# A change to a kernel

A Trainium2 kernel in raw Bass. Each change is traced through the code before it is run; then its result is given, and at the end why.

## The inputs

From the reference program:

~~~python
D_MODEL = 1024
BATCH = 1
SEQ = 128
DEPTH = 4
DEC_BATCH = 1
DEC_SEQ = 1024
PAST_LEN = 128
GRID_W = 64
N_MIXERS = 3
D_INNER = D_MODEL
RMS_EPS = 1e-6
RWKV_HEAD = 64
RWKV_HEADS = D_INNER // RWKV_HEAD
DECAY_LORA = 64
ICL_LORA = 64
GN_EPS = 64e-5
HEAD_DIM = 64
N_HEADS = D_INNER // HEAD_DIM
KV_HEADS = 4
Q_PER_KV = N_HEADS // KV_HEADS
ROPE_FREQS = HEAD_DIM // 4
ROPE_BASE = 10000.0
Q_BLOCK = 128
ATTN_IN_COLS = (N_HEADS + 2 * KV_HEADS) * HEAD_DIM + D_INNER
CONV_W = 3
N_LAYERS_A = (DEPTH + 2) // 3
N_LAYERS_B = (DEPTH + 1) // 3
N_LAYERS_C = DEPTH // 3
kernel_name = 'hybrid_rwkv7_gqa_shortconv_diffusion_step'
~~~

## The kernel

This version passes the check below. Parts that the changes do not touch are left out, as marked.

~~~python
from contextlib import ExitStack
import math
import numpy as np
import concourse.bass as bass
from concourse import mybir
from concourse.alu_op_type import AluOpType as ALU
ACT = mybir.ActivationFunctionType
F32 = mybir.dt.float32
P = 128
D = 1024
NB = D // P
CTX = 128
LAT = 1024
T = CTX + LAT
# ... lines 15 to 18 left out
HD = 64
# ... lines 20 to 22 left out
LEVELS = 7
# ... lines 24 to 26 left out
R_SW, R_A, R_R, R_K, R_KK, R_V = range(6)
class Core:
    pass
def build(nc, io, layers=(0, 1, 2, 3)):
# ... lines 31 to 37 left out
    with ctx:
# ... lines 39 to 44 left out
        g.ident = sb("ident", [P, P])
# ... lines 46 to 51 left out
        g.ps = ctx.enter_context(nc.psum_tensor("ps", [P, 8, 512], F32))
# ... lines 53 to 74 left out
    at = 0
# ... lines 76 to 83 left out
    at = chan_layout()[name] + i
# ... lines 85 to 102 left out
def phase_start(nc, g):
    io = g.io
    c = chan_layout()
    with ExitStack() as ctx:
        sem = Sems(nc, ctx)
# ... lines 108 to 112 left out
        at = 2 * wsz
        rows = g.arena[0:2, at:at + 3072]
# ... lines 115 to 194 left out
def phase_prenorm(nc, g, layer):
# ... lines 196 to 200 left out
    with ExitStack() as ctx:
        sem = Sems(nc, ctx)
# ... lines 203 to 231 left out
def load_slabs(sp, g, first, count, slab_in, proj_done, n0=0):
    def one(n, s, free=True):
        if free:
            sp.wait_ge(proj_done, n - WSLOTS + 1)
        src = g.io["w"][bass.ds(first - n0 + n, 1)].rearrange("o p k -> (o p) k")
# ... lines 237 to 257 left out
def project(pe, g, rhs, count, n0, slab_in, evacuated, proj_done):
    def one(n, u):
        s = (n0 + u) % WSLOTS
        bank = 3 * ((n0 + u) % 2)
# ... lines 262 to 285 left out
    at = 2 * (W_RWKV + NB)
# ... lines 287 to 290 left out
def phase_rwkv_project(nc, g, layer, j):
# ... lines 292 to 294 left out
    with ExitStack() as ctx:
        sem = Sems(nc, ctx)
# ... lines 297 to 313 left out
        def _(act):
            for m in range(4):
                arr = (A_R, A_K, A_V, A_G)[m]
                for b in range(NB):
# ... lines 318 to 324 left out
                    dst = g.scan_in[b::NB, arr].rearrange("t p n -> p t n")
# ... lines 326 to 354 left out
def phase_rwkv_lora(nc, g, j):
# ... lines 356 to 362 left out
    with ExitStack() as ctx:
        sem = Sems(nc, ctx)
        up_in, up_mm, up_sb, kc_ok, sq_ok, norm_mm, root_ok, clamp_ok, inv_ok, kk_ok = sem(
# ... lines 366 to 411 left out
        def _(act):
            for b in range(NB):
# ... lines 414 to 427 left out
                if b >= 2:
                    act.wait_ge(clamp_ok, b - 1)
                    act.wait_ge(inv_ok, b - 1)
# ... lines 431 to 434 left out
        def _(dve):
# ... lines 436 to 445 left out
            for b in range(NB):
# ... lines 447 to 449 left out
                nc.vector.tensor_scalar(root[b % 2], root[b % 2], 1e-12, None, ALU.max).then_inc(clamp_ok, 1)
                dve.wait_ge(clamp_ok, b + 1)
                if b >= 2:
                    dve.wait_ge(kk_stored[b % 2], 16 * (b // 2))
                nc.vector.reciprocal(inv[b % 2], root[b % 2]).then_inc(inv_ok, 1)
                dve.wait_ge(inv_ok, b + 1)
# ... lines 456 to 462 stand in the diff
    def take(*shape):
        n = int(np.prod(shape))
        ap = g.arena[:, at[0]:at[0] + n]
        at[0] += n
        assert at[0] <= 4 * NB * T
        names = "abcd"[:len(shape)]
        if len(shape) == 1:
            return ap
# ... lines 471 to 477 stand in the diff
    cum, d1, d0, kd, bb, eA, eR, eB = [take(4, P) for _ in range(8)]
# ... lines 479 to 486 stand in the diff
    hout = [stage[:, 1536 + i * 256:1792 + i * 256].rearrange("p (a b) -> p a b", a=4) for i in range(2)]
    def mask(name):
        return masks[:, MASKS[name]].rearrange("p (o d) n -> p o d n", o=1).to_broadcast([P, 2, 2, P])
    def sd(ap):
# ... lines 491 to 499 stand in the diff
    with ExitStack() as ctx:
# ... lines 501 to 509 stand in the diff
        block = ctx.enter_context(nc.Block())
        def each_pair(eng, fn):
            for q in range(6):
                fn(q, q % 2, q // 2)
            with eng.Fori(3, PAIRS // 2 - 1) as i:
                for p in range(2):
                    fn(2 * i + p, p, i)
            for q in range(PAIRS - 2, PAIRS):
                fn(q, q % 2, q // 2)
        known = lambda q: isinstance(q, int)
        @block.sync
        def _(sp):
            sp.dma_start(masks, io["masks"]).then_inc(const_in, 16)
            sp.dma_start(reset, io["reset"]).then_inc(const_in, 16)
            sp.dma_start(g.state[0:NB], io["state_in"][j]).then_inc(init_in, 16)
            def load_raw(q, p, i):
                for s in range(2):
                    n = 2 * q + s
                    back = (NB - 1 - n) if known(q) and q < CTX_PAIRS else ((NT + 1) * NB - 1) - n
                    f = lambda a0, a1, m: g.scan_in[bass.ds(m, 1), a0:a1].rearrange("o a p t -> p (o a) t")
                    sp.dma_start(raw[p][:, 0:6, 2 * s, :], f(A_SW0, A_V + 1, n)).then_inc(raw_in[p], 16)
                    sp.dma_start(raw[p][:, 2:6, 2 * s + 1, :], f(A_R, A_V + 1, back)).then_inc(raw_in[p], 16)
                    sp.dma_start(raw[p][:, 0:2, 2 * s + 1, :], f(A_SW1, A_A1 + 1, back)).then_inc(raw_in[p], 16)
                sp.dma_start(ka[p], io["ka"][j][bass.ds(q, 1)].rearrange("o p n -> (o p) n")).then_inc(raw_in[p], 16)
            load_raw(0, 0, 0)
            def pair(q, p, i):
                if not known(q) or q + 1 < PAIRS:
                    if not known(q) or q >= 1:
                        sp.wait_ge(tok_mm, 3 * q)
# ... lines 539 to 545 stand in the diff
                    sp.wait_ge(init_in, 16)
                    for_slot = 2 * q - NB
                    sp.dma_start(hin[p].rearrange("p (s d) n -> p s d n", s=2),
                                 g.state[bass.ds(for_slot, 2)].rearrange("s p d n -> p s d n")).then_inc(hin_in[p], 16)
# ... lines 550 to 646 stand in the diff
            chain_state(c, p)
            chain_y(c, p)
        @block.scalar
# ... lines 650 to 718 stand in the diff
                flat = lambda a: a.rearrange("p a n -> p (a n)")
                V.tensor_tensor_scan(flat(cum), reset, raw[p][:, R_SW].rearrange("p a n -> p (a n)"), 0.0, op0=ALU.mult, op1=ALU.add).then_inc(scan_ok, 1)
                dve.wait_ge(scan_ok, q + 1)
# ... lines 722 to 813 stand in the diff
            def prep(q, p):
# ... lines 815 to 823 stand in the diff
                    prep(q + 1, 1 - p)
            each_pair(pool, pair)
def phase_rwkv_finish(nc, g, j):
    og = g.big[0]
    load = [g.big[1], g.big[2]]
    YF, YB, RR, KK_, VV, GG, A0, A1 = range(8)
# ... lines 830 to 834 left out
    V, A = nc.vector, nc.scalar
    with ExitStack() as ctx:
        sem = Sems(nc, ctx)
        y_ok, mean_mm, yc_ok, sq_ok, var_mm, root_ok, inv_ok, yn_ok, ya_ok, as_ok, t_ok, kd_ok, p_ok, bonus_mm, bonus_ok, y2_ok, sig_ok, silu_ok, out_ok = sem(
            "y_ok", "mean_mm", "yc_ok", "sq_ok", "var_mm", "root_ok", "inv_ok", "yn_ok", "ya_ok", "as_ok", "t_ok", "kd_ok", "p_ok", "bonus_mm",
            "bonus_ok", "y2_ok", "sig_ok", "silu_ok", "out_ok")
        in_ = [sem(f"block_in{i}") for i in range(2)]
        block = ctx.enter_context(nc.Block())
        @block.sync
        def _(sp):
            for b in range(NB):
                if b >= 2:
                    sp.wait_ge(out_ok, b - 1)
                dst = lambda i: load[b % 2][:, i, :].rearrange("p (t n) -> p t n", n=P)
                sp.dma_start(dst(YF), g.scan_y[b::NB, :, 0].rearrange("t p n -> p t n")).then_inc(in_[b % 2], 16)
                sp.dma_start(dst(YB)[:, 0], g.scan_y[NB - 1 - b, :, 1]).then_inc(in_[b % 2], 16)
                for i in range(1, NT):
                    sp.dma_start(dst(YB)[:, i], g.scan_y[NB * (NT - i) + NB - 1 - b, :, 1]).then_inc(in_[b % 2], 16)
                for i, a in ((RR, A_R), (KK_, A_K), (VV, A_V), (GG, A_G), (A0, A_A0), (A1, A_A1)):
                    sp.dma_start(dst(i), g.scan_in[b::NB, a].rearrange("t p n -> p t n")).then_inc(in_[b % 2], 16)
        @block.tensor
        def _(pe):
            def heads(src, banks, done):
                for c in range(CH):
                    mm = pe.matmul(g.ps[:, banks + c, 0:CW] if banks < 6 else g.ps[:, 6, 0:CW], g.head_ones[:, :],
                                   src[:, c * CW:(c + 1) * CW], start=True, stop=True)
                mm.then_inc(done, 1)
            for b in range(NB):
                pe.wait_ge(y_ok, b + 1)
# ... lines 864 to 873 left out
        def _(act):
            for b in range(NB):
# ... lines 876 to 879 left out
                A.activation(sig, load[b % 2][:, GG, :], ACT.Sigmoid).then_inc(sig_ok, 1)
# ... lines 881 to 883 left out
                A.activation(sq, yy, ACT.Square).then_inc(sq_ok, 1)
                act.wait_ge(var_mm, b + 1)
                if b:
                    act.wait_ge(inv_ok, b)
                A.activation(as3(root), slot_view(g.ps[:, 0:3, :]), ACT.Sqrt, bias=g.eps[:, 0:1], scale=1.0 / HD).then_inc(root_ok, 1)
        @block.vector
        def _(dve):
            for b in range(NB):
# ... lines 892 to 895 left out
                V.tensor_tensor(yy, ld[:, YF, :], ld[:, YB, :], op=ALU.add).then_inc(y_ok, 1)
                dve.wait_ge(as_ok, b + 1)
                V.tensor_scalar(asum[b % 2], asum[b % 2], -2.0, ch(g, "k_a", 8 * j + b), ALU.add, ALU.mult).then_inc(t_ok, 1)
                dve.wait_ge(t_ok, b + 1)
                V.scalar_tensor_tensor(asum[b % 2], asum[b % 2], 2.0, ld[:, KK_, :], op0=ALU.add, op1=ALU.mult).then_inc(kd_ok, 1)
# ... lines 901 to 903 left out
                V.scalar_tensor_tensor(as3(yy), slot_view(g.ps[:, 0:3, :]), -1.0 / HD, as3(yy), op0=ALU.mult, op1=ALU.add).then_inc(yc_ok, 1)
# ... lines 905 to 940 left out
def phase_attention_project(nc, g):
# ... lines 942 to 946 left out
    V, A = nc.vector, nc.scalar
    QK = NB + 2
    with ExitStack() as ctx:
        sem = Sems(nc, ctx)
        v_in, tab_in, ctx_in, v_mm, v_ok, out_st, proj_done, sq_ok, norm_mm, rot_mm, ms_ok, root_ok, inv_ok, c_ok, s_ok, t_ok, q_ok, sig_ok, silu_ok, qw_ok = sem(
# ... lines 952 to 1059 left out
def phase_attention(nc, g):
    q, sg = g.big[1], g.big[2]
    keys, vals, _, _, _ = attn_memory(g)
# ... lines 1063 to 1068 left out
    V, A = nc.vector, nc.scalar
    SCALE = HD ** -0.5
    UNITS = 2 * NT
    rows = [slice(0, HD), slice(HD, P)]
    with ExitStack() as ctx:
        sem = Sems(nc, ctx)
        zero_ok, qz_ok, sc_mm, max_ok, bias_ok, exp_ok, rinv_ok, p_ok, tr_mm, tr_ok, pv_mm, o_ok = sem(
# ... lines 1076 to 1095 left out
        def _(pe):
# ... lines 1097 to 1111 left out
            def values(b, kv, u):
# ... lines 1113 to 1117 left out
                for m, (k0, kn) in enumerate(batches(t)):
                    bk = 6 + (batch_at(u) + m) % 2
# ... lines 1120 to 1150 left out
        def _(act):
            def head(b, u):
# ... lines 1153 to 1157 left out
                src = g.ps[:, 3 * s, 0:P] if t == 0 else slot_view(g.ps[:, 3 * s:3 * s + 3, :])
                dst = prob[s][:, 0:P] if t == 0 else as3(prob[s])
                A.activation(dst, src, ACT.Exp, bias=bias[s], scale=SCALE, accum_out=rsum[s]).then_inc(exp_ok, 1)
            def tail(b, u):
                t, s = u // 2, u % 2
                bt = BATCHES * b + batch_at(u)
                for m, (k0, kn) in enumerate(batches(t)):
                    act.wait_ge(tr_mm, bt + m + 1)
                    bk = 6 + (batch_at(u) + m) % 2
# ... lines 1167 to 1222 left out
def phase_conv(nc, g):
# ... lines 1224 to 1226 left out
    V, A = nc.vector, nc.scalar
    with ExitStack() as ctx:
        sem = Sems(nc, ctx)
        proj_done, evacuated, c_ok, u_ok, w1_ok, w0_ok, w2_ok, b_ok, sig_ok, silu_ok, out_ok = sem(
# ... lines 1231 to 1263 left out
        def _(dve):
            for b in range(NB):
# ... lines 1266 to 1275 left out
                for i, (_, a0, a1) in enumerate(token_ranges()):
                    V.scalar_tensor_tensor(cv[:, a0:a1 - 1], uu[:, a0 + 1:a1], w(2), cv[:, a0:a1 - 1], op0=ALU.mult, op1=ALU.add).then_inc(w2_ok, 1)
                dve.wait_ge(w2_ok, 2 * b + 2)
                V.tensor_copy(g.flag[:, 2:3], g.flag[:, 1:2]).then_inc(u_ok, 1)
# ... lines 1280 to 1285 left out
                dve.wait_ge(u_ok, b + 1)
                V.tensor_tensor(og[:, b, :], cv, gg, op=ALU.mult).then_inc(silu_ok, 1)
                dve.wait_ge(silu_ok, b + 1)
def residual(nc, g, ada, tmp, b, x_ok):
    for c, a0, a1 in token_ranges():
        nc.vector.scalar_tensor_tensor(g.x[:, b, a0:a1], tmp[:, b, a0:a1], ada[:, 16 + b, c:c + 1], g.x[:, b, a0:a1],
                                       op0=ALU.mult, op1=ALU.add).then_inc(x_ok, 1)
def phase_output(nc, g, layer):
# ... lines 1294 to 1302 left out
    V, A = nc.vector, nc.scalar
    with ExitStack() as ctx:
        sem = Sems(nc, ctx)
        proj_done, evacuated, sq_ok, sq_used, ms_ok, root_ok, rstd_ok, tmp_ok, x_ok = sem(
            "proj_done", "evacuated", "sq_ok", "sq_used", "ms_ok", "root_ok", "rstd_ok", "tmp_ok", "x_ok")
        slab_in = [sem(f"slab_in{i}") for i in range(WSLOTS)]
# ... lines 1309 to 1318 left out
        def _(act):
            for b in range(NB):
                act.wait_ge(proj_done, b + 1)
                A.copy(as3(m[:, b, :]), slot_view(g.ps[:, 3 * (b % 2):3 * (b % 2) + 3, :])).then_inc(evacuated, 1)
            act.wait_ge(evacuated, NB)
            for b in range(NB):
                if b >= 2:
                    act.wait_ge(sq_used, b - 1)
                A.activation(sq[b % 2], m[:, b, :], ACT.Square).then_inc(sq_ok, 1)
            act.wait_ge(ms_ok, 1)
            A.activation(root, ms, ACT.Sqrt).then_inc(root_ok, 1)
        @block.vector
        def _(dve):
            dve.wait_ge(sq_used, NB)
            V.tensor_scalar(as3(ms), slot_view(g.ps[:, 0:3, :]), 1.0 / D, RMS_EPS, ALU.mult, ALU.add).then_inc(ms_ok, 1)
# ... lines 1334 to 1352 left out
def constants():
    t = np.arange(P)
    row, col = t[:, None], t[None, :]
    out = {}
    masks = np.zeros((P, len(MASKS), 2, P), np.float32)
    def put(name, fwd, bwd):
        masks[:, MASKS[name], 0] = fwd
        masks[:, MASKS[name], 1] = bwd
    put("strict", row < col, row > col)
    put("incl", row <= col, row >= col)
# ... lines 1363 to 1371 stand in the diff
    reset[:, :, 0] = 0
    out["reset"] = reset.reshape(P, 4 * P)
    out["ident"] = np.eye(P, dtype=np.float32)
    out["ones"] = np.ones((P, P), np.float32)
    out["head_ones"] = (row // HD == col // HD).astype(np.float32)
    f = HD // 4
# ... lines 1378 to 1380 left out
    d = np.arange(P) % HD
# ... lines 1382 to 1392 left out
def columns(v):
    return np.asarray(v).reshape(-1, P).T
# ... lines 1395 to 1397 left out
def layout(i):
# ... lines 1399 to 1401 left out
    io["x"] = x.T.reshape(NB, P, T).transpose(1, 0, 2)
# ... lines 1403 to 1412 left out
    cols = np.concatenate([np.arange(h * HD, (h + 1) * HD) for h in order])
# ... lines 1414 to 1419 left out
    w += [slabs(wi[:, cols]), slabs(wi[:, D:D + 256]), slabs(wi[:, D + 512:][:, cols]), slabs(f["attn_w_out"][0][cols])]
# ... lines 1421 to 1424 left out
    for a, n in enumerate(("rwkv_decay2", "rwkv_icl2")):
# ... lines 1426 to 1431 left out
    st = f["state_rwkv"][0].transpose(0, 1, 2, 4, 3).reshape(2, 2, NB, P, HD)
    io["state_in"] = np.stack([st[:, 0], st[:, 1, ::-1]], 3)
    ka = f["rwkv_k_a"].reshape(2, NB, P)
    both = np.stack([ka, ka[:, ::-1]], -1)
    both = np.tile(both.reshape(2, 4, 2, P, 2), (1, NT, 1, 1, 1))
    io["ka"] = both.transpose(0, 1, 3, 2, 4).reshape(2, PAIRS, P, 4)
    return {k: np.ascontiguousarray(v) for k, v in io.items()}
OUTS = {"y": (P, NB, T), "state_out": (2, NB, P, 2, HD), "k_out": (P, 2, P), "v_out": (P, 256)}
def program(nc, arrays, **kw):
    io = {k: nc.dram_tensor(f"in_{k}", a.shape, F32, kind="ExternalInput").ap() for k, a in arrays.items()}
    io.update({k: nc.dram_tensor(f"out_{k}", s, F32, kind="ExternalOutput").ap() for k, s in OUTS.items()})
# ... lines 1443 to 1447 left out
    both = np.stack([fwd, bwd], 1).reshape(2, 2, 16, HD, HD).transpose(0, 1, 2, 4, 3)
# ... lines 1449 to 1460 left out
~~~

## The check

Each version is built for the chip and then run in the instruction-level simulator with its race detector on. The run must end, and the outputs must be finite and agree with the reference within bounds. A version can fail by a data race, a semaphore race, a deadlock, NaN or inf, wrong values, a read of memory that it has not written, or a refusal by the build. The simulator fills memory that was never written with NaN and refuses most reads of bytes that still belong to an earlier tile.

## Change 1, to the kernel above

~~~diff
--- before.py
+++ after.py
@@ -456,7 +456,7 @@
                 nc.vector.tensor_tensor(inv[b % 2], inv[b % 2], kc[b % 2], op=ALU.mult).then_inc(kk_ok, 1)
 PAIRS = NT * NB // 2
 CTX_PAIRS = NB // 2
-MASKS = {name: i for i, name in enumerate(("strict", "incl", "lv0", "lv0t", "lv1", "lv2", "lv3", "lv4", "lv5", "lv6", "eye"))}
+MASKS = {name: i for i, name in enumerate(("strict", "incl", "lv0t", "lv1", "lv2", "lv3", "lv4", "lv5", "eye"))}
 def phase_scan(nc, g, j):
     io = g.io
     at = [0]
@@ -471,7 +471,8 @@
         return ap.rearrange("p (%s) -> p %s" % (" ".join(names), " ".join(names)), **dict(zip(names, shape)))
     raw = [take(6, 4, P) for _ in range(2)]
     ka = [take(4) for _ in range(2)]
-    wA, wR, wK, wB = [[take(4, P) for _ in range(2)] for _ in range(4)]
+    wA, wR = [[take(4, P) for _ in range(2)] for _ in range(2)]
+    wB, wK = [[[take(4, P) for _h in range(2)] for _ in range(2)] for _ in range(2)]
     inv_t, tak_t, trb_t, trk_t = [[[take(4, P) for _h in range(2)] for _ in range(2)] for _ in range(4)]
     tokB, tokK, tokV = [[take(4, P) for _ in range(2)] for _ in range(3)]
     tab_t, X, XT, U = [[take(4, P) for _h in range(2)] for _ in range(4)]
@@ -479,8 +480,8 @@
     masks = take(len(MASKS), 2, P)
     reset = take(4 * P)
     f_in, f_out = [[take(4) for _ in range(2)] for _ in range(2)]
-    rhs_sb_, sa_sb_ = [[take(4, HD) for _h in range(2)] for _ in range(2)]
-    hs, hn = take(4, HD), take(4, HD)
+    rhs_sb, sa_sb, hs = take(4, P), take(4, P), take(4, P)
+    hn = take(4, HD)
     stage = g.stage[:, :, :].rearrange("p a b -> p (a b)")
     ystage = [stage[:, i * 512:(i + 1) * 512].rearrange("p (a b) -> p a b", a=4) for i in range(2)]
     hin = [stage[:, 1024 + i * 256:1280 + i * 256].rearrange("p (a b) -> p a b", a=4) for i in range(2)]
@@ -491,9 +492,9 @@
         return ap.rearrange("p (s d) n -> p s d n", s=2)
     def bank(i):
         return g.ps[:, i, :].rearrange("p (a n) -> p a n", a=4)
-    b_u, b_x, b_xt, b_ch = [[bank(2 * i), bank(2 * i + 1)] for i in range(4)]
-    ch_rhs = [g.ps[:, 6 + h, 0:256].rearrange("p (a n) -> p a n", a=4) for h in range(2)]
-    ch_sa = [g.ps[:, 6 + h, 256:512].rearrange("p (a n) -> p a n", a=4) for h in range(2)]
+    b_u, b_x, b_xt = [[bank(2 * i), bank(2 * i + 1)] for i in range(3)]
+    b_rhs, b_sa = bank(6), bank(7)
+    b_st = g.ps[:, 6, 0:256].rearrange("p (a n) -> p a n", a=4)
     rows = [slice(0, HD), slice(HD, P)]
     cols = rows
     V = nc.vector
@@ -501,9 +502,10 @@
         sem = Sems(nc, ctx)
         const_in, init_in, scan_ok, d1_ok, d0_ok, exp_ok, fac_ok, t_ok, kd_ok, b_ok, w_ok, wp_ok = sem(
             "const_in", "init_in", "scan_ok", "d1_ok", "d0_ok", "exp_ok", "fac_ok", "t_ok", "kd_ok", "b_ok", "w_ok", "wp_ok")
-        gram_mm, u_mm, x_mm, late_mm, tok_mm = sem("gram_mm", "u_mm", "x_mm", "late_mm", "tok_mm")
-        tab_ok, x0_ok, eye_ok, u_ok, xa_ok, xt_ok, late_ok, tok_ok = sem(
-            "tab_ok", "x0_ok", "eye_ok", "u_ok", "xa_ok", "xt_ok", "late_ok", "tok_ok")
+        gram_mm, x1_mm, u_mm, x_mm, t_mm, f_mm, late_mm, tok_mm = sem(
+            "gram_mm", "x1_mm", "u_mm", "x_mm", "t_mm", "f_mm", "late_mm", "tok_mm")
+        zero_ok, zero_k_ok, tab_ok, x0_ok, eye_ok, x1_ok, u_ok, xa_ok, xt_ok, u6_ok, inv_ok, late_ok, tok_ok = sem(
+            "zero_ok", "zero_k_ok", "tab_ok", "x0_ok", "eye_ok", "x1_ok", "u_ok", "xa_ok", "xt_ok", "u6_ok", "inv_ok", "late_ok", "tok_ok")
         rhs_mm, sa_mm, st_mm, y_mm, rhs_ok, sa_ok, y_ok, hs_ok, hn_ok, ho_ok = sem(
             "rhs_mm", "sa_mm", "st_mm", "y_mm", "rhs_ok", "sa_ok", "y_ok", "hs_ok", "hn_ok", "ho_ok")
         raw_in, hin_in, y_stored, h_stored = [[sem(f"{n}{i}") for i in range(2)] for n in ("raw_in", "hin_in", "y_stored", "h_stored")]
@@ -539,7 +541,7 @@
                     sp.wait_ge(init_in, 16)
                     load_raw(q + 1, 1 - p, 0)
                 if not known(q) or q >= CTX_PAIRS:
-                    sp.wait_ge(hs_ok, 4 * (q - 1))
+                    sp.wait_ge(hs_ok, 2 * (q - 1))
                     sp.wait_ge(init_in, 16)
                     if not known(q) or q >= 2 * CTX_PAIRS:
                         sp.wait_ge(h_stored[p], 16 * i - 16)
@@ -550,97 +552,137 @@
             each_pair(sp, pair)
         @block.tensor
         def _(pe):
-            def units():
-                return range(4)
+            U4 = range(4)
             def chain_rhs(c, p):
-                pe.wait_ge(hs_ok, 4 * c + 4)
-                pe.wait_ge(y_ok, 2 * c)
-                for h in range(2):
-                    for u in units():
-                        pe.matmul(ch_rhs[h][:, u, :], wA[p][rows[h], u, :], hs[rows[h], u, :], start=True, stop=False)
-                        mm = pe.matmul(ch_rhs[h][:, u, :], tak_t[p][h][:, u, :], tokV[p][:, u, cols[h]], start=False, stop=True)
-                    mm.then_inc(rhs_mm, 1)
+                pe.wait_ge(hs_ok, 2 * c + 2)
+                pe.wait_ge(hn_ok, 2 * c)
+                pe.wait_ge(tok_ok, 3 * c + 3)
+                for u in U4:
+                    pe.matmul(b_rhs[:, u, :], wA[p][:, u, :], hs[:, u, :], start=True, stop=False)
+                    for h in range(2):
+                        for z in range(2):
+                            mm = pe.matmul(b_rhs[rows[z], u, cols[h]], tak_t[p][h][:, u, cols[z]], tokV[p][:, u, cols[h]],
+                                           start=False, stop=True)
+                mm.then_inc(rhs_mm, 1)
             def chain_sa(c, p):
-                for h in range(2):
-                    pe.wait_ge(rhs_ok, 2 * c + h + 1)
-                    for u in units():
-                        mm = pe.matmul(ch_sa[h][:, u, :], inv_t[p][h][:, u, :], rhs_sb_[h][:, u, :], start=True, stop=True)
-                    mm.then_inc(sa_mm, 1)
+                pe.wait_ge(rhs_ok, c + 1)
+                for u in U4:
+                    for h in range(2):
+                        for z in range(2):
+                            mm = pe.matmul(b_sa[rows[z], u, cols[h]], inv_t[p][h][:, u, cols[z]], rhs_sb[:, u, cols[h]],
+                                           start=True, stop=True)
+                mm.then_inc(sa_mm, 1)
             def chain_state(c, p):
-                for h in range(2):
-                    pe.wait_ge(sa_ok, 2 * c + h + 1)
-                    for u in units():
-                        pe.matmul(ch_rhs[h][rows[h], u, :], tokB[p][:, u, cols[h]], sa_sb_[h][:, u, :], start=True, stop=False)
-                        mm = pe.matmul(ch_rhs[h][rows[h], u, :], tokK[p][:, u, cols[h]], tokV[p][:, u, cols[h]], start=False, stop=True)
-                    mm.then_inc(st_mm, 1)
+                pe.wait_ge(sa_ok, c + 1)
+                for u in U4:
+                    for h in range(2):
+                        pe.matmul(b_st[rows[h], u, :], tokB[p][:, u, cols[h]], sa_sb[:, u, cols[h]], start=True, stop=False)
+                        mm = pe.matmul(b_st[rows[h], u, :], tokK[p][:, u, cols[h]], tokV[p][:, u, cols[h]], start=False, stop=True)
+                mm.then_inc(st_mm, 1)
             def chain_y(c, p):
-                for h in range(2):
-                    pe.wait_ge(hn_ok, 2 * c + h + 1)
-                    for u in units():
-                        out = b_ch[h][rows[h], u, :]
-                        pe.matmul(out, sa_sb_[h][:, u, :], trb_t[p][h][:, u, :], start=True, stop=False)
-                        pe.matmul(out, hs[rows[h], u, :], wR[p][rows[h], u, :], start=False, stop=False)
+                for u in U4:
+                    pe.matmul(b_sa[:, u, :], hs[:, u, :], wR[p][:, u, :], start=True, stop=False)
+                    for h in range(2):
+                        out = b_sa[rows[h], u, :]
+                        pe.matmul(out, sa_sb[:, u, cols[h]], trb_t[p][h][:, u, :], start=False, stop=False)
                         mm = pe.matmul(out, tokV[p][:, u, cols[h]], trk_t[p][h][:, u, :], start=False, stop=True)
-                    mm.then_inc(y_mm, 1)
+                mm.then_inc(y_mm, 1)
+            def tok_split(bk, src):
+                pe.wait_ge(const_in, 32)
+                for h in range(2):
+                    for u in U4:
+                        mm = pe.transpose(bk[:, u, cols[h]], src[h][rows[h], u, :], g.ident[rows[h], cols[h]])
+                mm.then_inc(tok_mm, 1)
             def pair(q, p, i):
                 chain = not known(q) or q >= 1
                 c = q - 1
-                pe.wait_ge(w_ok, 2 * q + 2)
-                pe.wait_ge(wp_ok, 2 * q + 2)
+                pe.wait_ge(w_ok, 3 * q + 3)
+                for h in range(2):
+                    if chain:
+                        pe.wait_ge(late_ok, 6 * q - 4 + h)
+                    for u in U4:
+                        mm = pe.matmul(b_u[h][:, u, :], wB[p][h][:, u, :], wA[p][:, u, :], start=True, stop=True)
+                    mm.then_inc(gram_mm, 1)
                 if chain:
-                    pe.wait_ge(tok_ok, 3 * q)
+                    chain_rhs(c, 1 - p)
+                if chain:
                     pe.wait_ge(late_ok, 6 * q)
                 for h in range(2):
-                    for u in units():
-                        mm = pe.matmul(b_u[h][:, u, :], wB[p][rows[h], u, :], wA[p][rows[h], u, :], start=True, stop=True)
-                    mm.then_inc(gram_mm, 1)
-                for h in range(2):
-                    for u in units():
-                        mm = pe.matmul(b_x[h][:, u, :], wA[p][rows[h], u, :], wB[p][rows[h], u, :], start=True, stop=True)
-                    mm.then_inc(gram_mm, 1)
-                for k in range(1, LEVELS):
+                    pe.wait_ge(eye_ok, 2 * q + h + 1)
+                    for u in U4:
+                        mm = pe.transpose(b_x[h][:, u, :], XT[h][:, u, :], g.ident[:, :])
+                    mm.then_inc(x1_mm, 1)
+                if chain:
+                    chain_sa(c, 1 - p)
+                for k in range(1, LEVELS - 1):
                     for h in range(2):
                         if k == 1:
-                            pe.wait_ge(tab_ok, 2 * q + h + 1)
-                            pe.wait_ge(eye_ok, 4 * q + 2 * h + 2)
+                            pe.wait_ge(x1_ok, 2 * q + h + 1)
                         else:
                             pe.wait_ge(xa_ok, 10 * q + 2 * (k - 2) + h + 1)
-                            pe.wait_ge(xt_ok, 12 * q + 2 * (k - 2) + h + 1)
-                        for u in units():
+                        for u in U4:
                             mm = pe.matmul(b_u[h][:, u, :], tab_t[h][:, u, :], X[h][:, u, :], start=True, stop=True)
                         mm.then_inc(u_mm, 1)
-                    if chain:
-                        {1: chain_rhs, 2: chain_sa, 3: chain_state, 4: chain_y}.get(k, lambda c, p: None)(c, 1 - p)
+                        if k > 1:
+                            for u in U4:
+                                mm = pe.transpose(b_xt[h][:, u, :], X[h][:, u, :], g.ident[:, :])
+                            mm.then_inc(t_mm, 1)
+                    if chain and k == 2:
+                        chain_state(c, 1 - p)
+                    if chain and k == 3:
+                        chain_y(c, 1 - p)
+                    if k == 4:
+                        if chain:
+                            pe.wait_ge(hn_ok, 2 * q)
+                        for u in U4:
+                            mm = pe.transpose(b_rhs[:, u, :], raw[p][:, R_V, u, :], g.ident[:, :])
+                        mm.then_inc(tok_mm, 1)
+                    if k == 5:
+                        if chain:
+                            pe.wait_ge(y_ok, q)
+                        tok_split(b_sa, wB[p])
                     for h in range(2):
-                        pe.wait_ge(u_ok, 12 * q + 2 * (k - 1) + h + 1)
-                        if k < LEVELS - 1:
-                            for u in units():
-                                pe.matmul(b_x[h][:, u, :], XT[h][:, u, :], U[h][:, u, :], start=True, stop=True)
-                        for u in units():
-                            mm = pe.matmul(b_xt[h][:, u, :], U[h][:, u, :], XT[h][:, u, :], start=True, stop=True)
+                        pe.wait_ge(u_ok, 10 * q + 2 * (k - 1) + h + 1)
+                        if k > 1:
+                            pe.wait_ge(xt_ok, 10 * q + 2 * (k - 2) + h + 1)
+                        for u in U4:
+                            mm = pe.matmul(b_x[h][:, u, :], XT[h][:, u, :], U[h][:, u, :], start=True, stop=True)
                         mm.then_inc(x_mm, 1)
                 for h in range(2):
-                    for u in units():
-                        mm = pe.matmul(b_u[h][:, u, :], wK[p][rows[h], u, :], wA[p][rows[h], u, :], start=True, stop=True)
+                    pe.wait_ge(xa_ok, 10 * q + 8 + h + 1)
+                    for u in U4:
+                        d = u % 2
+                        mm = pe.matmul(b_u[h][rows[1 - d], u, 0:HD], tab_t[h][:, u, cols[1 - d]], X[h][:, u, cols[d]], start=True, stop=True)
+                    mm.then_inc(u_mm, 1)
+                    for u in U4:
+                        mm = pe.transpose(b_xt[h][:, u, :], X[h][:, u, :], g.ident[:, :])
+                    mm.then_inc(t_mm, 1)
+                pe.wait_ge(wp_ok, 3 * q + 3)
+                pe.wait_ge(tok_ok, 3 * q + 1)
+                tok_split(b_rhs, wK[p])
+                for h in range(2):
+                    pe.wait_ge(u6_ok, 4 * q + 2 * h + 2)
+                    pe.wait_ge(xt_ok, 10 * q + 8 + h + 1)
+                    for u in U4:
+                        d = u % 2
+                        mm = pe.matmul(b_x[h][rows[d], u, 0:HD], U[h][:, u, 0:HD], inv_t[p][h][:, u, cols[1 - d]], start=True, stop=True)
+                    mm.then_inc(f_mm, 1)
+                for h in range(2):
+                    for u in U4:
+                        mm = pe.matmul(b_u[h][:, u, :], wK[p][h][:, u, :], wA[p][:, u, :], start=True, stop=True)
                     mm.then_inc(late_mm, 1)
                 for h in range(2):
-                    for u in units():
-                        mm = pe.matmul(b_x[h][:, u, :], wB[p][rows[h], u, :], wR[p][rows[h], u, :], start=True, stop=True)
+                    for u in U4:
+                        mm = pe.matmul(b_xt[h][:, u, :], wB[p][h][:, u, :], wR[p][:, u, :], start=True, stop=True)
                     mm.then_inc(late_mm, 1)
                 for h in range(2):
-                    pe.wait_ge(xt_ok, 12 * q + 10 + h + 1)
-                    for u in units():
-                        mm = pe.matmul(b_xt[h][:, u, :], wK[p][rows[h], u, :], wR[p][rows[h], u, :], start=True, stop=True)
+                    pe.wait_ge(inv_ok, 4 * q + 2 * h + 2)
+                    for u in U4:
+                        mm = pe.matmul(b_x[h][:, u, :], wK[p][h][:, u, :], wR[p][:, u, :], start=True, stop=True)
                     mm.then_inc(late_mm, 1)
-                for t, (bk, src) in enumerate(((b_u[0], wB[p]), (b_u[1], wK[p]), (b_x[0], raw[p][:, R_V]))):
-                    pe.wait_ge(late_ok, 6 * q + t + 1)
-                    for u in units():
-                        mm = pe.transpose(bk[:, u, :], src[:, u, :], g.ident[:, :])
-                    mm.then_inc(tok_mm, 1)
             pe.wait_ge(const_in, 32)
             each_pair(pe, pair)
             c, p = PAIRS - 1, 1
-            pe.wait_ge(tok_ok, 3 * PAIRS)
             pe.wait_ge(late_ok, 6 * PAIRS)
             chain_rhs(c, p)
             chain_sa(c, p)
@@ -650,69 +692,94 @@
         def _(act):
             A = nc.scalar
             def chain_rhs(c):
-                for h in range(2):
-                    act.wait_ge(rhs_mm, 2 * c + h + 1)
-                    A.copy(rhs_sb_[h], ch_rhs[h]).then_inc(rhs_ok, 1)
+                act.wait_ge(rhs_mm, c + 1)
+                A.copy(rhs_sb, b_rhs).then_inc(rhs_ok, 1)
             def chain_sa(c):
-                for h in range(2):
-                    act.wait_ge(sa_mm, 2 * c + h + 1)
-                    act.wait_ge(y_mm, 2 * c)
-                    A.copy(sa_sb_[h], ch_sa[h]).then_inc(sa_ok, 1)
+                act.wait_ge(sa_mm, c + 1)
+                A.copy(sa_sb, b_sa).then_inc(sa_ok, 1)
             def chain_out(c, p, i, ctx_pair):
-                act.wait_ge(ho_ok, 4 * c + 4)
+                act.wait_ge(ho_ok, c + 1)
                 n = 2 * c
                 dst = (io["state_out"][j] if ctx_pair else g.state)[bass.ds(n, 2)].rearrange("s p d n -> p s d n")
                 act.dma_start(dst, hout[p].rearrange("p (s d) n -> p s d n", s=2)).then_inc(h_stored[p], 16)
-                for h in range(2):
-                    act.wait_ge(y_mm, 2 * c + h + 1)
-                    if h == 0:
-                        act.wait_ge(y_stored[p], 16 * i)
-                    A.copy(ystage[p][rows[h]], b_ch[h][rows[h]]).then_inc(y_ok, 1)
-                act.wait_ge(y_ok, 2 * c + 2)
+            def chain_y(c, p, i):
+                act.wait_ge(y_mm, c + 1)
+                act.wait_ge(y_stored[p], 16 * i)
+                A.copy(ystage[p], b_sa).then_inc(y_ok, 1)
+                act.wait_ge(y_ok, c + 1)
+                n = 2 * c
                 act.dma_start(g.scan_y[bass.ds(n, 2)].rearrange("s p d n -> p s d n"),
                               ystage[p].rearrange("p (s d) n -> p s d n", s=2)).then_inc(y_stored[p], 16)
-            def exps(q):
+            def exps(q, which=range(6)):
                 act.wait_ge(d0_ok, q + 1)
-                act.wait_ge(w_ok, 2 * q)
-                act.wait_ge(wp_ok, 2 * q)
+                act.wait_ge(w_ok, 3 * q)
+                act.wait_ge(wp_ok, 3 * q)
                 s_ = -DECAY_SCALE
-                for d, out, src, sign in ((0, eB, d1, -s_), (1, eB, d0, s_), (0, eA, d0, s_), (1, eA, d1, -s_),
-                                          (0, eR, d1, s_), (1, eR, d0, -s_)):
+                todo = ((0, eB, d1, -s_), (1, eA, d1, -s_), (0, eR, d1, s_), (1, eB, d0, s_), (0, eA, d0, s_), (1, eR, d0, -s_))
+                for e in which:
+                    d, out, src, sign = todo[e]
                     A.activation(sd(out)[:, :, d, :], sd(src)[:, :, d, :], ACT.Exp, scale=sign).then_inc(exp_ok, 1)
             def factors(q, p):
                 s_ = -DECAY_SCALE
                 for d, out, src, col in ((0, f_in[p], cum, HD - 1), (1, f_out[p], cum, HD - 1), (0, f_out[p], d1, P - 1), (1, f_in[p], d1, P - 1)):
                     A.activation(out.rearrange("p (s d) -> p s d", s=2)[:, :, d], sd(src)[:, :, d, col], ACT.Exp, scale=s_).then_inc(fac_ok, 1)
-            def tok(q, p):
-                for t, (bk, dst) in enumerate(((b_u[0], tokB[p]), (b_u[1], tokK[p]), (b_x[0], tokV[p]))):
-                    act.wait_ge(tok_mm, 3 * q + t + 1)
-                    A.copy(dst, bk).then_inc(tok_ok, 1)
+            def tok(q, t, bk, dst):
+                act.wait_ge(tok_mm, 3 * q + t + 1)
+                A.copy(dst, bk).then_inc(tok_ok, 1)
             exps(0)
             factors(0, 0)
             def pair(q, p, i):
                 chain = not known(q) or q >= 1
                 c = q - 1
+                nxt = not known(q) or q + 1 < PAIRS
+                ci = i - 1 if p == 0 else i
                 if chain:
                     chain_rhs(c)
+                for h in range(2):
+                    act.wait_ge(x1_mm, 2 * q + h + 1)
+                    A.copy(X[h], b_x[h]).then_inc(x1_ok, 1)
+                if chain:
                     chain_sa(c)
-                if not known(q) or q + 1 < PAIRS:
-                    exps(q + 1)
-                if chain:
-                    chain_out(c, 1 - p, i - 1 if p == 0 else i, known(q) and c < CTX_PAIRS)
-                if not known(q) or q + 1 < PAIRS:
-                    factors(q + 1, 1 - p)
-                tok(q, p)
+                for k in range(2, LEVELS):
+                    for h in range(2):
+                        act.wait_ge(t_mm, 10 * q + 2 * (k - 2) + h + 1)
+                        if k == LEVELS - 1:
+                            for d in range(2):
+                                A.copy(sd(U[h])[rows[1 - d], :, d, 0:HD], sd(b_u[h])[rows[1 - d], :, d, 0:HD]).then_inc(u6_ok, 1)
+                        A.copy(XT[h] if k < LEVELS - 1 else inv_t[p][h], b_xt[h]).then_inc(xt_ok, 1)
+                    if k == 2 and nxt:
+                        exps(q + 1, range(2))
+                    if k == 3:
+                        if nxt:
+                            exps(q + 1, range(2, 6))
+                        if chain:
+                            chain_y(c, 1 - p, ci)
+                    if k == 4:
+                        if chain:
+                            chain_out(c, 1 - p, ci, known(q) and c < CTX_PAIRS)
+                        if nxt:
+                            factors(q + 1, 1 - p)
+                        tok(q, 0, b_rhs, tokV[p])
+                    if k == 5:
+                        tok(q, 1, b_sa, tokB[p])
+                tok(q, 2, b_rhs, tokK[p])
+                for h in range(2):
+                    act.wait_ge(f_mm, 2 * q + h + 1)
+                    act.wait_ge(xt_ok, 10 * q + 8 + h + 1)
+                    for d in range(2):
+                        A.copy(sd(inv_t[p][h])[rows[d], :, d, cols[1 - d]], sd(b_x[h])[rows[d], :, d, 0:HD]).then_inc(inv_ok, 1)
             each_pair(act, pair)
             c = PAIRS - 1
             chain_rhs(c)
             chain_sa(c)
             chain_out(c, 1, PAIRS // 2 - 1, False)
+            chain_y(c, 1, PAIRS // 2 - 1)
             for p in range(2):
                 act.wait_ge(y_stored[p], 16 * (PAIRS // 2))
                 act.wait_ge(h_stored[p], 16 * (PAIRS // 2))
         @block.vector
         def _(dve):
-            def prep_a(q, p, i):
+            def prep_decay(q, p, i):
                 dve.wait_ge(raw_in[p], 112 * i + 112)
                 dve.wait_ge(exp_ok, 6 * q)
                 dve.wait_ge(fac_ok, 4 * q)
@@ -722,92 +789,87 @@
                 V.tensor_tensor(d1, cum, cum[:, :, HD - 1:HD].to_broadcast([P, 4, P]), op=ALU.subtract).then_inc(d1_ok, 1)
                 dve.wait_ge(d1_ok, q + 1)
                 V.tensor_tensor(d0, d1, raw[p][:, R_SW], op=ALU.subtract).then_inc(d0_ok, 1)
-                dve.wait_ge(w_ok, 2 * q)
-                dve.wait_ge(wp_ok, 2 * q)
+            def prep_k(q, p):
+                dve.wait_ge(wp_ok, 3 * q)
                 for u in range(4):
                     V.tensor_scalar(kd[:, u, :], raw[p][:, R_A, u, :], -1.0, ka[p][:, u:u + 1], ALU.add, ALU.mult).then_inc(t_ok, 1)
                 dve.wait_ge(t_ok, 4 * q + 4)
                 V.scalar_tensor_tensor(kd, kd, 1.0, raw[p][:, R_K], op0=ALU.add, op1=ALU.mult).then_inc(kd_ok, 1)
+            def prep_ab(q, p):
                 V.tensor_tensor(bb, raw[p][:, R_KK], raw[p][:, R_A], op=ALU.mult).then_inc(b_ok, 1)
-            def prep_b(q, p):
+                dve.wait_ge(exp_ok, 6 * q + 6)
+                V.scalar_tensor_tensor(wA[p], raw[p][:, R_KK], -1.0, eA, op0=ALU.mult, op1=ALU.mult).then_inc(w_ok, 1)
                 dve.wait_ge(b_ok, q + 1)
-                dve.wait_ge(exp_ok, 6 * q + 2)
-                if not known(q) or q >= 2:
-                    dve.wait_ge(y_mm, 2 * q - 2)
-                V.tensor_tensor(wB[p], bb, eB, op=ALU.mult).then_inc(w_ok, 1)
-                dve.wait_ge(exp_ok, 6 * q + 4)
-                V.scalar_tensor_tensor(wA[p], raw[p][:, R_KK], -1.0, eA, op0=ALU.mult, op1=ALU.mult).then_inc(w_ok, 1)
+                for h in range(2):
+                    V.tensor_tensor(wB[p][h][rows[h]], bb[rows[h]], eB[rows[h]], op=ALU.mult).then_inc(w_ok, 1)
+            def wide(f, h):
+                return f[rows[h]].rearrange("p (a n) -> p a n", n=1).to_broadcast([HD, 4, HD])
             def start_state(c, p, i, ctx_pair):
-                dve.wait_ge(y_mm, 2 * c)
+                dve.wait_ge(y_mm, c)
                 dve.wait_ge(fac_ok, 4 * c + 4)
                 if not ctx_pair:
                     dve.wait_ge(hin_in[p], 16 * (i - CTX_PAIRS // 2) + 16)
-                for u in range(4):
+                for h in range(2):
                     if ctx_pair:
-                        V.memset(hs[:, u, :], 0.0).then_inc(hs_ok, 1)
+                        V.memset(hs[rows[h], :, cols[h]], 0.0).then_inc(hs_ok, 1)
                     else:
-                        V.tensor_scalar(hs[:, u, :], hin[p][:, u, :], f_in[p][:, u:u + 1], None, ALU.mult).then_inc(hs_ok, 1)
+                        V.tensor_tensor(hs[rows[h], :, cols[h]], hin[p][rows[h]], wide(f_in[p], h), op=ALU.mult).then_inc(hs_ok, 1)
             def new_state(c, p, i):
-                dve.wait_ge(hs_ok, 4 * c + 4)
-                dve.wait_ge(ho_ok, 4 * c)
-                for h in range(2):
-                    dve.wait_ge(st_mm, 2 * c + h + 1)
-                    V.tensor_tensor(hn[rows[h]], ch_rhs[h][rows[h]], hs[rows[h]], op=ALU.add).then_inc(hn_ok, 1)
+                dve.wait_ge(hs_ok, 2 * c + 2)
+                dve.wait_ge(ho_ok, c)
+                dve.wait_ge(st_mm, c + 1)
+                for h in range(2):
+                    V.tensor_tensor(hn[rows[h]], b_st[rows[h]], hs[rows[h], :, cols[h]], op=ALU.add).then_inc(hn_ok, 1)
                 dve.wait_ge(hn_ok, 2 * c + 2)
                 dve.wait_ge(h_stored[p], 16 * i)
-                for u in range(4):
-                    V.tensor_scalar(hout[p][:, u, :], hn[:, u, :], f_out[p][:, u:u + 1], None, ALU.mult).then_inc(ho_ok, 1)
+                V.tensor_tensor(hout[p], hn, f_out[p].rearrange("p (a n) -> p a n", n=1).to_broadcast([P, 4, HD]), op=ALU.mult).then_inc(ho_ok, 1)
             def pair(q, p, i):
                 chain = not known(q) or q >= 1
                 c = q - 1
                 ci = (i - 1 if p == 0 else i)
                 nxt = not known(q) or q + 1 < PAIRS
                 for h in range(2):
-                    dve.wait_ge(gram_mm, 4 * q + h + 1)
+                    dve.wait_ge(gram_mm, 2 * q + h + 1)
                     V.tensor_tensor(sd(tab_t[h]), sd(b_u[h]), mask("strict"), op=ALU.mult).then_inc(tab_ok, 1)
-                for h in range(2):
                     dve.wait_ge(tab_ok, 2 * q + h + 1)
                     V.tensor_tensor(sd(XT[h]), sd(tab_t[h]), mask("lv0t"), op=ALU.mult).then_inc(x0_ok, 1)
-                    dve.wait_ge(gram_mm, 4 * q + 2 + h + 1)
-                    V.tensor_tensor(sd(X[h]), sd(b_x[h]), mask("lv0"), op=ALU.mult).then_inc(x0_ok, 1)
-                for h in range(2):
-                    dve.wait_ge(x0_ok, 4 * q + 2 * h + 2)
+                    dve.wait_ge(x0_ok, 2 * q + h + 1)
                     V.tensor_tensor(sd(XT[h]), sd(XT[h]), mask("eye"), op=ALU.add).then_inc(eye_ok, 1)
-                    V.tensor_tensor(sd(X[h]), sd(X[h]), mask("eye"), op=ALU.add).then_inc(eye_ok, 1)
-                if chain:
-                    start_state(c, 1 - p, ci, known(q) and c < CTX_PAIRS)
-                for k in range(1, LEVELS):
+                for k in range(1, LEVELS - 1):
                     for h in range(2):
                         dve.wait_ge(u_mm, 12 * q + 2 * (k - 1) + h + 1)
-                        if k >= 2:
-                            dve.wait_ge(x_mm, 12 * q + 2 * (k - 2) + h + 1)
+                        if k == 1:
+                            dve.wait_ge(f_mm, 2 * q)
+                        else:
+                            dve.wait_ge(x_mm, 10 * q + 2 * (k - 2) + h + 1)
                         V.tensor_tensor(sd(U[h]), sd(b_u[h]), mask(f"lv{k}"), op=ALU.mult).then_inc(u_ok, 1)
                     for h in range(2):
-                        dve.wait_ge(x_mm, 12 * q + 2 * (k - 1) + h + 1)
-                        if k < LEVELS - 1:
-                            V.tensor_tensor(X[h], b_x[h], X[h], op=ALU.add).then_inc(xa_ok, 1)
-                            V.tensor_tensor(XT[h], b_xt[h], XT[h], op=ALU.add).then_inc(xt_ok, 1)
-                        else:
-                            if not known(q) or q >= 2:
-                                dve.wait_ge(sa_mm, 2 * q - 2)
-                            V.tensor_tensor(inv_t[p][h], b_xt[h], XT[h], op=ALU.add).then_inc(xt_ok, 1)
+                        dve.wait_ge(x_mm, 10 * q + 2 * (k - 1) + h + 1)
+                        V.tensor_tensor(X[h], b_x[h], X[h], op=ALU.add).then_inc(xa_ok, 1)
                     if k == 1 and nxt:
-                        prep_a(q + 1, 1 - p, i if p == 0 else i + 1)
+                        prep_decay(q + 1, 1 - p, i if p == 0 else i + 1)
+                    if k == 2 and nxt:
+                        prep_k(q + 1, 1 - p)
                     if k == 3 and chain:
                         new_state(c, 1 - p, ci)
                     if k == 5 and nxt:
-                        prep_b(q + 1, 1 - p)
-                if not known(q) or q >= 2:
-                    dve.wait_ge(y_mm, 2 * q - 2)
-                for t, (bk, dst, m) in enumerate(((b_u, tak_t, "strict"), (b_x, trb_t, "incl"), (b_xt, trk_t, "incl"))):
+                        dve.wait_ge(y_mm, q)
+                        prep_ab(q + 1, 1 - p)
+                start_state(q, p, i, known(q) and q < CTX_PAIRS)
+                for t, (bk, dst, m) in enumerate(((b_u, tak_t, "strict"), (b_xt, trb_t, "incl"), (b_x, trk_t, "incl"))):
                     for h in range(2):
                         dve.wait_ge(late_mm, 6 * q + 2 * t + h + 1)
                         V.tensor_tensor(sd(dst[p][h]), sd(bk[h]), mask(m), op=ALU.mult).then_inc(late_ok, 1)
+            V.memset(hs, 0.0).then_inc(zero_ok, 1)
+            for p in range(2):
+                for h in range(2):
+                    V.memset(wB[p][h], 0.0).then_inc(zero_ok, 1)
+            dve.wait_ge(zero_ok, 5)
             dve.wait_ge(const_in, 32)
-            prep_a(0, 0, 0)
-            prep_b(0, 0)
+            prep_decay(0, 0, 0)
+            prep_k(0, 0)
+            prep_ab(0, 0)
             each_pair(dve, pair)
-            start_state(PAIRS - 1, 1, PAIRS // 2 - 1, False)
             new_state(PAIRS - 1, 1, PAIRS // 2 - 1)
         @block.gpsimd
         def _(pool):
@@ -815,9 +877,15 @@
                 pool.wait_ge(kd_ok, q + 1)
                 pool.wait_ge(exp_ok, 6 * q + 6)
                 if not known(q) or q >= 2:
-                    pool.wait_ge(y_mm, 2 * q - 2)
-                nc.gpsimd.tensor_tensor(wK[p], kd, eB, op=ALU.mult).then_inc(wp_ok, 1)
+                    pool.wait_ge(y_mm, q - 1)
+                for h in range(2):
+                    nc.gpsimd.tensor_tensor(wK[p][h][rows[h]], kd[rows[h]], eB[rows[h]], op=ALU.mult).then_inc(wp_ok, 1)
+                pool.wait_ge(wp_ok, 3 * q + 2)
                 nc.gpsimd.tensor_tensor(wR[p], raw[p][:, R_R], eR, op=ALU.mult).then_inc(wp_ok, 1)
+            for p in range(2):
+                for h in range(2):
+                    nc.gpsimd.memset(wK[p][h], 0.0).then_inc(zero_k_ok, 1)
+            pool.wait_ge(zero_k_ok, 4)
             prep(0, 0)
             def pair(q, p, i):
                 if not known(q) or q + 1 < PAIRS:
@@ -1363,9 +1431,10 @@
     for k in range(LEVELS):
         n = 1 << k
         low = (row // n == col // n + 1) & ((row // n) % 2 == 1)
-        put(f"lv{k}", low, low.T)
         if k == 0:
             put("lv0t", low.T, low)
+        elif k < LEVELS - 1:
+            put(f"lv{k}", low, low.T)
     put("eye", row == col, row == col)
     out["masks"] = masks
     reset = np.ones((P, 4, P), np.float32)
~~~

### Trace

1. Hunks in order.
 - `MASKS` drops `lv0` and `lv6`.
 - `wB`, `wK` become per head; `hs` widens to `[4,P]`; `rhs_sb`, `sa_sb` merge heads.
 - Banks: `b_rhs`=6, `b_sa`=7, `b_st`=bank 6 columns 0:256.
 - New semaphores `x1_mm, t_mm, f_mm, zero_ok, zero_k_ok, x1_ok, u6_ok, inv_ok`.
 - SP: `hs_ok` threshold becomes `2*(q-1)`.
 - PE, ACT, DVE, Pool bodies are rewritten; the mask constants follow.

2. Space, per partition in floats of 512 for `[4,P]`. `wB`, `wK` grow by 4 tiles, +2048. `rhs_sb_`+`sa_sb_`+`hs` were 4·256+256=1280 and become 1536, +256. Masks drop two, −512. Net +1792. Total: raw 2·3072=6144; ka 8; wA,wR 2048; wB,wK 4096; the four transposed sets 16·512=8192; tok 6·512=3072; tab_t,X,XT,U 8·512=4096; eight temporaries 4096; masks 9·256=2304; reset 512; f 16; three 1536; hn 256. Sum 36376. The limit is 4·8·1152=36864 by `assert at[0] <= 4 * NB * T`. It fits by 488 floats.

3. PE counts per pair: gram 2, x1 2, u 5·2+2=12, x 10, t 4·2+2=10, f 2, late 6, tok 3. DVE: tab 2, x0 2, eye 2, u_ok 10, xa 10, late_ok 6. ACT: xt 10, u6 4, inv 4, x1_ok 2, tok_ok 3. DVE waits `u_mm` at 12q+…, `x_mm` at 10q+…, ACT `t_mm` at 10q+2(k−2)+h+1: all agree.

4. Is `tok_mm` matched at SP? SP waits `tok_mm` 3q before loading raw of q+1 into slot 1−p, last used by q−1. PE's third token of q−1 is `tok_split(b_rhs, wK)`, after the raw V transpose. Other raw readers are DVE `prep_decay`, `prep_ab`, `prep_k`, and Pool wR of q−1. PE's third tok of q−1 follows `wp_ok ≥ 3(q−1)+3`, covering Pool; `w_ok ≥ 3(q−1)+3` at pair start covers DVE. prep_k feeds kd, which feeds wK. The `bb` reads are covered by wB. Closed.

5. `w_ok`: wA then two wB, 3 per pair. One wait on `exp_ok 6q+6` covers eA and eB. `wp_ok`: 2 wK + 1 wR. Pool waits `3q+2` before wR. The raw dependency of Pool's wR is through kd_ok, which is after raw_in. For wR slot reuse the wait is `y_mm ≥ q−1`: chain q−2 done. Late wK uses by PE in pair q−2 precede chain_y(q−2). Closed.

6. Reuse of wA, wB by `prep_ab(q+1, 1-p)` at k=5: `y_mm ≥ q` means chain_y(q−1) done, in PE pair q at k=3. Slot 1−p held q−1; PE's readers precede. At q=0 the wait is 0. wB zero halves come from DVE memsets ordered by `zero_ok 5`. Pool's memsets use `zero_k_ok 4`. PE reads wK full height after `wp_ok`, on the same in-order Pool queue with an explicit completion wait. Quadrant starts: `rows[1]` starts at 64 for both inputs; legal.

7. `exps` of q+1 overwrite eA, eB, eR. Waits: `w_ok 3(q+1)`, `wp_ok 3(q+1)`. `exps(q+1)` runs on ACT in pair q, called with q+1, so thresholds are 3q+3: pair q's products. For wp_ok, Pool computes wK of q from kd, produced in DVE pair q−1. Available. d0_ok(q+1) comes from DVE pair q at k=1. ACT waits at k=2 after t_mm; DVE prep_decay waits `exp_ok 6q` with its q+1, i.e. 6(q+1), done in pair q−1. `fac_ok` 4(q+1) is done at pair q−1 k=4. Closed.

8. ACT order in a pair: chain_rhs(c), X copy, chain_sa, k=2 XT copy, exps(2), k=3 XT, exps, chain_y, k=4 XT, chain_out, factors, tok V, k=5 XT, tok B, k=6. PE order: gram, chain_rhs, x1, chain_sa, k=1 u/x, k=2 u,t, chain_state, x; k=3 u,t,chain_y,x; k=4 u,t, wait `hn_ok 2q`, V transpose, x; k=5 u,t, wait `y_ok q`, tok B, x. PE k=4 waits hn_ok from DVE after k=3 X adds: DVE needs only PE x_mm k=3. Fine. ACT chain_y needs y_mm from PE k=3: fine. ACT at k=4 waits ho_ok from DVE new_state, fine. DVE new_state waits `h_stored[p] 16*i`, from earlier ACT DMA. Fine. At k=5 DVE's prep_ab waits `exp_ok 6q+12`, done at ACT k=3. Pool: exps needed too. No cycle.

9. chain_state waits `sa_ok c+1` and writes `b_st` in bank 6 over b_rhs; ACT's rhs copy finished, through rhs_ok at chain_sa. chain_y writes bank 7 after sa_ok. hs in chain_y is old hs; DVE start_state(q) waits `y_mm ≥ q`. Correct. `hn_ok 2c` before chain_rhs protects bank 6 from DVE; and tok_ok 3c+3 protects it from the K token copy. V token into bank 6 after hn_ok; K token after `tok_ok 3q+1`. Bank 7: B token after y_ok; chain_sa of next pair needs rhs_ok only after tok_ok 3c+3. Closed.

10. Accumulation bits in chain_rhs: for each u, start over all 128 partitions and columns u·128..+128, then four partial adds in `[rows z, cols h]`. The next u's start clears the bank's bits, but u's group is finished. chain_state: per u, per h, group on rows[h], start and stop consecutive. chain_y likewise: the start covers all rows, then rows[h] pieces add, two per h, bits set. Chain_sa: single start matmuls. Each `start` on one quadrant pair clears only bits. Closed.

11. Algebra. hs is block diagonal by head: rows[h], cols[h]; wA full times hs gives token × (h, d). tak_t lhsT `[:, u, cols z]` writes rows z. Good. inv_t as lhsT is XT-like, matching the former use: formerly inv_t=XT final, with XT = transpose of X. Now inv_t = transpose(X after k=5) plus the f block. Old: XT += Uᵀ XT, i.e. b_xt = matmul(lhsT U, rhs XT). New f: lhsT U[:,u,0:64], rhs inv_t[:, cols[1−d]], output rows[d], placed at cols[1−d]. U6 = lower-left block for d=0: L[rows 1, cols 0]; stored U rows[1−d], columns 0:64.

12. Does the f matmul read all 128 rows of U, with rows[d] columns 0:64 stale? U rows[d] hold k=5's U, finite. inv_t `[:, cols[1−d]]` after level 5 is block diagonal in 64 blocks, so rows[d] there are zero. Stale finite times zero gives nothing. For d=0, out = Σ over rows 1 of U[r, i]·inv_t[r, 64+j], matching Uᵀ XT. Mask lv6 forward is rows≥64, cols<64: rows[1−d] with cols[d]; backward d=1: rows 0, cols 1. The u matmul uses tab_t columns cols[1−d] into rows[1−d], X columns cols[d], output columns 0:64. Agrees, and strict masks the table.

13. Do ACT u6 copies race? `U` k=5 is read by PE x matmul; u6 copy waits t_mm at k=6, issued after xa_ok k=5, hence after x_mm k=5. `b_u` written first, u_mm precedes t_mm on PE, whose matmuls complete in order. DVE's next U write waits `f_mm 2q`. PE's f waits `u6_ok 4q+2h+2`. PE late writes b_u[h] after f of both h, hence after u6. Next gram writes b_u[h] after `late_ok 6q−4+h` = 6(q−1)+2+h: tak h=0 needs count 1, and 2 suffices; h=1, 3. Closed.

14. `b_xt` late for h writes after xt_ok of both h. `b_x[h]` wK/wR waits `inv_ok 4q+2h+2`. ACT inv copy writes inv_t quadrants after xt_ok wait. PE chain_sa of c reads inv_t: it waits rhs_ok c+1, set by ACT later than inv copies on the ACT queue; moreover PE itself waited inv_ok 4q+4. f matmul reads inv_t[h] cols[1−d] for u of either d, and the copy writes after f_mm. Closed. inv_t slot reuse at q+2: chain_sa(q) preceded t_mm. XT at k=1: PE x reads XT from eye; ACT k=2 XT copy waits t_mm k=2, which follows xa_ok k=1, so x_mm. DVE's next XT write waits gram q+1; ACT's last XT write k=5 was awaited by PE. X copy at x1: X's last reader (transposes k=6) is earlier on PE; DVE k=1 X add waits x_mm. X at k=1 after transposing XT = L-part: XT comes from tab_t·lv0t (+eye), X its transpose, replacing lv0. b_x[h] x1 copy against the k=1 x matmul: `x1_ok` awaited.

15. New-data reads: DVE k=1 `U` read bank b_u after u_mm. PE transposes against `g.ident[rows[h], cols[h]]`: 64×64 identity at partitions 64 for h=1, source `[rows[h],u,:]`, out `[128,64]`. Shapes hold. tokB columns by head match old transposed layout. tokB reuse: chain_state(c) precedes PE tok B of q. tokV at k=4: ACT overwrites `tokV[p]`, single or double buffer by p; old chain used p. tokV[p] last read by chain_y(q−2). Fine. `tak_t` writes slot p: chain_y(q−2) awaited via the y_mm wait in start_state(q) (≥ q). 

16. hin: SP wait `hs_ok 2(q−1)`: hin[p] was read by start_state(q−2), which ends at 2(q−1). Good. start_state(q) now occurs in pair q; it uses hin_in i, `i − CTX_PAIRS//2` with CTX_PAIRS=4: hin begins at q=4, i=2, count 16. `fac_ok 4q+4` done in pair q−1. h_stored wait at SP for q≥8: `16i−16`. At q=8, i=4, 48: pairs 0,2,4 for p=0... state slot q−4=4 stored with c=4, its third store at p=0. That store is issued in ACT pair 5. Factors for q+1 overwrite slot 1−p, whose f_out is read by new_state(q−1); ACT chain_out waits ho_ok q first, before factors. At q=0 no prior. Closed.

17. Loop-known: start_state(q) flag in the loop is symbolic → False; pairs 0..5 cover contexts. Broadcasting `wide` on `[HD,4,HD]` is a stride-0 operand, as `cum` already uses.

18. Forecast: every count and bank closes. The riskiest new access is f reading stale U rows and inv_t in place, closed by the zero blocks and by `u6_ok 4q+2h+2`. On q=0, U and inv_t are fully written before it. A small residue remains in fine race detection. The version is expected to pass.

Verdict before the run: it passes the check (chance of passing: 77 in 100).

### Result

The version failed with a data race.

~~~text
PsumBankConflict: PSUM bank conflict (core 0): PE WRITE(ps) and the earlier PE WRITE(ps) both use PSUM bank 7, partitions 0-31, and nothing orders them: the earlier instruction is PE instruction #1376 and engine PE is only synchronized with PE instructions through #1356. PSUM collision: two Tensor Engine matmuls from different row tiles (stationary operands at SBUF partitions 0 and 64, tiling mode 64x128) write the same PSUM bank quadrant (partitions 0-127 and 0-127) without ordering. The PE array runs different row tiles of one tiling mode concurrently; on trn2 this is NRT error 1004 (PSUM_COLLISION) at 4 or more fp32 columns per matmul and silently wrong sums at 1-2 columns.
Prior Instruction I-2328 :  PE Matmult out=[dt.float32@ps_set+3968:[[4096, 128], [1, 64]]] in=[dt.float32@ident_set:[[128, 64], [1, 64]], dt.float32@arena_set+8584:[[36864, 64], [1, 128]]] start_tensor_calc=True stop_tensor_calc=True is_transpose=True tile_size=(64, 128) tile_position=(0, 0) 
Current Instruction I-2329 :  PE Matmult out=[dt.float32@ps_set+3648:[[4096, 128], [1, 64]]] in=[dt.float32@ident_set+8256:[[128, 64], [1, 64]], dt.float32@arena_set+2368008:[[36864, 64], [1, 128]]] start_tensor_calc=True stop_tensor_calc=True is_transpose=True tile_size=(64, 128) tile_position=(64, 0) 
~~~

## Trying a fix

The message names two PE transposes writing bank 7, out offsets 3968 (prior) and 3648 (current). Bank 7 starts at 7·512=3584, so these are u=3 with `cols[0]` and u=0 with `cols[1]`. The arena offset 8584 is `wB[0][0]` at 8200 plus 3·128; 2368008 is 64·36864 plus 8712, `wB[0][1]` from partition 64. Both come from `tok_split(b_sa, wB[p])`. Its new line slices `src[h][rows[h], u, :]` and `g.ident[rows[h], cols[h]]`, giving row tiles (0, 0) and (64, 0), while each output covers all 128 partitions of one bank with no order between them. Step 15 checked only shapes. A repair can keep one row tile. Separate banks or a wait between heads would also do, but `wB` and `wK` already hold zeros in their other half, so full-height operands suffice. The same helper serves `wK` in bank 6. Other printed matmuls of the scan use full-height operands.

~~~diff
--- before.py
+++ after.py
@@ -592,5 +592,5 @@
                 for h in range(2):
                     for u in U4:
-                        mm = pe.transpose(bk[:, u, cols[h]], src[h][rows[h], u, :], g.ident[rows[h], cols[h]])
+                        mm = pe.matmul(bk[:, u, cols[h]], src[h][:, u, :], g.ident[:, cols[h]], start=True, stop=True)
                 mm.then_inc(tok_mm, 1)
             def pair(q, p, i):
~~~

Each product now contracts over 128 partitions, so every write of `tok_split` comes from one full-height row tile, for `wB` and `wK` alike. The identity's 64 columns pick head h's channels, giving the same values; `w_ok` and `wp_ok` already cover the zeroed halves, which the gram reads too. Instruction counts, semaphores and space are unchanged. The remaining risk is a fault hidden later: the in-place f block, the accumulation of `chain_rhs` in partial regions, or the final chain. Passing is more likely than not. Chance of passing: 82 in 100.

The patched version stopped with an error in the simulator.

~~~text
RuntimeError: I-2429: start=False matmul into ps outside an open accumulation group in that PSUM bank (none started, already stopped, or the data belongs to another group): missing start=True?
~~~

### A second try, on top of the first

The run shows the first fault gone: no bank conflict is reported, and a fault it had hidden now shows. I-2429 lies shortly after the transposes of pair 0, and in the scan the first `start=False` stands in `chain_rhs`, run in pair 1, so that is the likely place. Per u it opens one group over `b_rhs[:, u, :]`, then issues four adds on quarters of it, each with `stop=True`. These early stops close the group, and a later quarter adds outside any open one. The change set this off by merging the heads; step 10 weighed only the bits. `chain_y` has one full-height start too, and a stop for each `rows[h]`. A repair can give each start the region that its own adds and its one stop cover. Moving the stops alone would leave regions of different shape.

~~~diff
--- before.py
+++ after.py
@@ -559,9 +559,8 @@
                 pe.wait_ge(tok_ok, 3 * c + 3)
                 for u in U4:
-                    pe.matmul(b_rhs[:, u, :], wA[p][:, u, :], hs[:, u, :], start=True, stop=False)
                     for h in range(2):
-                        for z in range(2):
-                            mm = pe.matmul(b_rhs[rows[z], u, cols[h]], tak_t[p][h][:, u, cols[z]], tokV[p][:, u, cols[h]],
-                                           start=False, stop=True)
+                        out = b_rhs[:, u, cols[h]]
+                        pe.matmul(out, wA[p][:, u, :], hs[:, u, cols[h]], start=True, stop=False)
+                        mm = pe.matmul(out, tak_t[p][h][:, u, :], tokV[p][:, u, cols[h]], start=False, stop=True)
                 mm.then_inc(rhs_mm, 1)
             def chain_sa(c, p):
@@ -582,7 +581,7 @@
             def chain_y(c, p):
                 for u in U4:
-                    pe.matmul(b_sa[:, u, :], hs[:, u, :], wR[p][:, u, :], start=True, stop=False)
                     for h in range(2):
                         out = b_sa[rows[h], u, :]
+                        pe.matmul(out, hs[:, u, cols[h]], wR[p][:, u, :], start=True, stop=False)
                         pe.matmul(out, sa_sb[:, u, cols[h]], trb_t[p][h][:, u, :], start=False, stop=False)
                         mm = pe.matmul(out, tokV[p][:, u, cols[h]], trk_t[p][h][:, u, :], start=False, stop=True)
~~~

Every group in `chain_rhs` and `chain_y` now starts, adds and stops on one identical region before the next group starts, as `chain_state` does. `hs[:, u, cols[h]]` yields the same products. All contractions stay at 128 partitions, so no second row tile appears, and each semaphore still rises once per call. The chain, the dynamic loop and the final values remain untested, so a further hidden fault is possible but less likely than a pass. Chance of passing: 80 in 100.

The patched version passed the check.

The run confirms that full-height operands in `tok_split` and one region per group clear both messages, with values within bounds; the patched version was not run on a chip. The first patch cures the row-tile conflict, which a chip would meet. The second only keeps the simulator's rule on groups, since a chip would form the same sums with or without it. It gives up the full-height starts that spanned both heads. The `chain_rhs` and `chain_y` hunks ran together, so neither is proven alone. "Step 15 checked only shapes" is false: it also matched "tokB columns by head".

## Why change 1 failed

The deciding rule for the first fault is in its message, and the Trainium skill's PSUM page agrees: different row tiles may not write one bank at the same time, and software must order them. A chip would be harmed, since 64 columns is above the four at which error 1004 was measured. The original kernel transposed with the full `g.ident[:, :]` and sent its per-head `rows[h]` products to a separate bank for each head.

The second rule is the simulator's: in this kernel, a matmul with `start=False` must fall where an accumulation group is open and not already stopped. Before the change, `chain_rhs` and `chain_y` gave each start, its adds and its one stop the same region. The sums on a chip did not hang on those early stops: by the same page the last-matmul flag has no observable effect there, and the bits set by the wider start stay set until the next start.

The trace in hindsight. Step 15 went wrong. It tested the shapes, with "Shapes hold.", and the column layout. That both heads share `bk`, and so one bank across all partitions, was not followed up, although `rows[h]` sets the row tile.

Step 9 checked bank 7 only across engines and across phases of PE work. Step 13 relied on PE matmuls completing in order, which does not keep two row tiles from writing a bank concurrently.

Step 10 followed the written bits and noted that the start of `chain_y` covers all rows while its pieces cover `rows[h]`. It did not ask what the early stops of `chain_rhs` do to the group that its remaining adds still need. The claim of step 18 that "every count and bank closes" is false for bank 7, and for bank 6 in the K token.

Two lists would have shown both faults: for each PE instruction, the stationary start partition and the output bank; and for each accumulation group, the region of its start, of each add and of each stop. The counts of step 3 and the space sum of 36376 floats stand.

To carry over. When a change slices a matmul's or transpose's contraction operands to `rows[h]`, check that instructions from different row tiles of one tiling mode do not write the same PSUM bank and quadrants with only the queue between them, even at disjoint columns. A wait for the earlier one's completion also orders them. When it merges accumulation groups, check that no add falls where a stop has already closed its group.
